# A change to a kernel

A Trainium2 kernel in raw Bass. Each change is traced through the code before it is run; then its result is given, and at the end why.

## The inputs

From the reference program:

~~~python
D_MODEL = 1024
BATCH = 1
SEQ = 1024
DEPTH = 2
DEC_BATCH = 8
DEC_SEQ = 8
PAST_LEN = 4096
PAGE_SIZE = 128
HEAD_DIM = 64
GMLP_HEADS = 8
GMLP_WIDTH = GMLP_HEADS * HEAD_DIM
CHUNK = 128
ATTN_HEADS = 8
KV_HEADS = 2
GQA_GROUP = ATTN_HEADS // KV_HEADS
ATTN_WIDTH = ATTN_HEADS * HEAD_DIM
KV_WIDTH = KV_HEADS * HEAD_DIM
WINDOW = 128
ROPE_THETA = 10000.0
MIX_WIDTH = GMLP_WIDTH + ATTN_WIDTH
IN_WIDTH = 2 * GMLP_WIDTH + ATTN_WIDTH + 2 * KV_WIDTH
D_FF = 2816
CONV_WIDTH = 3
LN_EPS = 1e-5
DEEPNORM_ALPHA = (2.0 * DEPTH) ** 0.25
DEEPNORM_BETA = (8.0 * DEPTH) ** -0.25
NEG_INF = -1e30
kernel_name = "hybrid_gmlp_swa_sink_convffn_deepnorm_step"
_drawn_inputs = setup_inputs
def setup_inputs(seed: int = 0) -> dict:
    key = jax.random.key(seed)
    ks = jax.random.split(key, 24)
    def nrm(k, shape, scale):
        return jax.random.normal(k, shape, jnp.float32) * scale
    return {
        "x_prompt": nrm(ks[0], (BATCH, SEQ, D_MODEL), 1.0),
        "x_sample": nrm(ks[1], (DEC_BATCH, DEC_SEQ, D_MODEL), 1.0),
        "cache_swa_k": nrm(ks[2], (DEPTH, DEC_BATCH, WINDOW, KV_HEADS, HEAD_DIM), 1.0),
        "cache_swa_v": nrm(ks[3], (DEPTH, DEC_BATCH, WINDOW, KV_HEADS, HEAD_DIM), 1.0),
        "cache_conv": nrm(ks[4], (DEPTH, DEC_BATCH, CONV_WIDTH - 1, 2 * D_FF), 1.0),
        "w_in": nrm(ks[5], (DEPTH, D_MODEL, IN_WIDTH), D_MODEL ** -0.5),
        "gmlp_ln_g": 1.0 + nrm(ks[6], (DEPTH, GMLP_HEADS, HEAD_DIM), 0.02),
        "gmlp_ln_b": nrm(ks[7], (DEPTH, GMLP_HEADS, HEAD_DIM), 0.02),
        "w_spatial": nrm(ks[8], (DEPTH, GMLP_HEADS, CHUNK, CHUNK), 0.5 * CHUNK ** -0.5),
        "b_spatial": 1.0 + nrm(ks[9], (DEPTH, GMLP_HEADS, CHUNK), 0.02),
        "attn_sinks": nrm(ks[10], (DEPTH, ATTN_HEADS), 0.5),
        "w_out": nrm(ks[11], (DEPTH, MIX_WIDTH, D_MODEL), MIX_WIDTH ** -0.5 * DEEPNORM_BETA),
        "ln1_g": 1.0 + nrm(ks[12], (DEPTH, D_MODEL), 0.02),
        "ln1_b": nrm(ks[13], (DEPTH, D_MODEL), 0.02),
        "w_up": nrm(ks[14], (DEPTH, D_MODEL, 2 * D_FF), D_MODEL ** -0.5),
        "conv_w": nrm(ks[15], (DEPTH, CONV_WIDTH, 2 * D_FF), CONV_WIDTH ** -0.5),
        "conv_b": nrm(ks[16], (DEPTH, 2 * D_FF), 0.02),
        "w_down": nrm(ks[17], (DEPTH, D_FF, D_MODEL), D_FF ** -0.5 * DEEPNORM_BETA),
        "ln2_g": 1.0 + nrm(ks[18], (DEPTH, D_MODEL), 0.02),
        "ln2_b": nrm(ks[19], (DEPTH, D_MODEL), 0.02),
    }
def setup_inputs(seed=0):
    import zlib
    import numpy as np
    out = dict(_drawn_inputs(seed))
    spreads = {}
    factors = {'gmlp_ln_g': 2.733,
     'gmlp_ln_b': 2.867,
     'b_spatial': 8.0,
     'attn_sinks': 8.0,
     'conv_b': 6.132}
    for name, (base, spread) in spreads.items():
        noise = np.random.default_rng([zlib.crc32(name.encode()), seed]).standard_normal(out[name].shape)
        drawn = base * np.exp(spread * noise) if base else spread * noise
        out[name] = __import__('jax').numpy.asarray(drawn.astype(out[name].dtype))
    for name, factor in factors.items():
        out[name] = (out[name] * factor).astype(out[name].dtype)
    return out
~~~

## The kernel

This version passes the check below. Parts that the changes do not touch are left out, as marked.

~~~python
from contextlib import ExitStack
import numpy as np
import concourse.bass as bass
from concourse import mybir
F32 = mybir.dt.float32
F32R = mybir.dt.float32r
ACT = mybir.ActivationFunctionType
ALU = mybir.AluOpType
AX = mybir.AxisListType
P = 128
D, SEQ, DEPTH, DB, DS = 1024, 1024, 2, 8, 8
HD, HEADS, KV, WINDOW, PAST = 64, 8, 2, 128, 4096
DFF = 2816
NS = DB * DS
T = SEQ + NS
KD = D // P
HK = KD // 2
NB = SEQ // P
HT = SEQ // 2
# ... lines 20 to 35 left out
NTOK = NB + 1
# ... lines 37 to 42 left out
OUTU = len(G3) * KD
WIO = INT + OUTU
# ... lines 45 to 62 stand in the diff
X_AT = {62: 0, 64: 1, 68: 2, 70: 3, 72: 8}
C0 = HS - 2
# ... lines 65 to 73 left out
def tokens(t):
    return P if t < NB else NS
# ... lines 76 to 78 left out
        at = 1 if b == 0 else GM_V * (b - 1) + 5
    elif step == GM_V:
        at = GM_V * (b + 1) + (0 if last else 1)
    elif step <= 4 or last:
        at = GM_V * b + step
    else:
        at = GM_V * b + step + 1
    return n0 * GM_V + at
def slot_of(t):
    return CORD.index(t) % 3
def ln_n(l, t):
    return 2 * l * NTOK + CORD.index(t)
def z_n(l, t):
    return l * (NTOK + len(BY_POOL)) + CORD.index(t)
def bn_n(l, t):
    return l * (NTOK + len(STATS)) + CORD.index(t)
def ln2_n(l, t):
    return (2 * l + 1) * NTOK + DORD.index(t)
# ... lines 97 to 103 stand in the diff
    return l * NEGS + 2 * KP + len(KGRP) * which + g
def group_of(k):
    return min(k // 4, 2)
def x_n(l, t):
    return l * NTOK + (DORD.index(t) if l else t)
def s_n(l, t, half):
    return l * (NTOK + len(STATS)) + NTOK + STATS.index((t, half))
def c_n(l, t):
    return l * NTOK + CORD.index(t)
# ... lines 113 to 140 left out
def trunk(nc, x_prompt, x_sample, cache_k, cache_v, cache_conv, w_in, gmlp_g, gmlp_b, w_spatial,
# ... lines 142 to 145 left out
    with ctx:
        base = 16512
        cursor = [base]
        def at(name, shape, off, dt=F32):
            return nc.alloc_sbuf_tensor_at(name, shape, dt, offset=off)
# ... lines 151 to 162 left out
        ident = new("ident", [P, P])
        zero2 = new("zero2", [P, 2])
# ... lines 165 to 184 left out
        ring_off = cursor[0]
        cursor[0] += 4 * 4096
        x_off = cursor[0]
        f_off = x_off + 2 * KD * T * 4
# ... lines 189 to 259 left out
        w21 = at("w21", [P, KP, HT], d_off + 32768)
        w12 = at("w12", [P, KP, HT], raw_off)
# ... lines 262 to 267 stand in the diff
        rz_top, rz_bot = at("rz_top", [P, 4, D], f_off), at("rz_bot", [P, 4, D], r_off)
        rzd = [rz_top[:, t, :] for t in range(4)] + [rz_bot[:, t, :] for t in range(4)] + [at("rzd8", [P, D], ring_off + 10240)]
        gain = [at("gain0", [P, D], x_off + 64512), at("gain1", [P, D], ring_off + 6144), at("gain2", [P, D], r_off + 16384),
                at("gain3", [P, D], mask_off)]
        assert r_off + 5 * 4096 <= h_off + 13 * 4352
        bst = at("bst", [P, NTOK, 12], mask_off + 4096)
        mv2 = at("mv2", [P, NTOK, 2], mask_off + 4544)
        rst2 = at("rst2", [P, NTOK, 1], mask_off + 4640)
        nmr2 = at("nmr2", [P, NTOK, 1], mask_off + 4704)
# ... lines 277 to 281 left out
        ps = ctx.enter_context(nc.psum_tensor("ps", [P, 8, 512], F32))
        S = {}
# ... lines 284 to 319 left out
            return "d_tile", 4 * (l * NP + p) + 4
# ... lines 321 to 354 left out
        def half_of(t, half):
            return rzd[t][0:tokens(t), HT * half:HT * half + HT]
# ... lines 357 to 368 left out
        def half(f, which, h):
# ... lines 370 to 402 left out
        def _(sp):
# ... lines 404 to 454 left out
            def first_gains(l):
                for n in range(2):
                    sp.dma_start(gain[n][:], (ln1_g, ln1_b)[n][l].partition_broadcast(P)).then_inc(S["gain_landed"], 16)
# ... lines 458 to 537 left out
            def body(l):
# ... lines 539 to 581 left out
                sp.dma_start(o_gv[l].rearrange("b t h d -> (b t) (h d)"), cb[0:NS, :]).then_inc(S["gv_out"], 16)
# ... lines 583 to 638 left out
                for f in range(FT):
# ... lines 640 to 652 left out
                        act_rows(l, f - 1)
                    if f >= RB + 2 and f % RB == 2:
# ... lines 655 to 663 stand in the diff
                    if s == 5:
                        z_back(l, NB)
# ... lines 666 to 706 left out
        def _(pool):
            pool.memset(zero2[:], 0.0)
            pool.memset(epsT[:], EPS).then_inc(S["pad_ok"], 1)
            def lo_in(l, j):
                slot = j % 4
                pool.wait_ge(S["w_hi"], l * WIO + j + 1)
                pool.tensor_tensor(wl[j % 2][:], wraw[slot // 2][:, :, 128 * (slot % 2):128 * (slot % 2) + 128],
                                   wh[j % 2][:].bitcast(F32), ALU.subtract).then_inc(S["w_lo"], 1)
            def lo_out(l, c):
# ... lines 716 to 719 left out
                pool.tensor_tensor(rl[c % 2][:], wrow[(c + 2) % 4][:], rh[c % 2][:].bitcast(F32), ALU.subtract).then_inc(S["w_lo"], 1)
            def rotate(l, b):
# ... lines 722 to 732 left out
                pool.tensor_tensor(swq[p][:], swq[p][:], sinT[:, cols].unsqueeze(1).to_broadcast([P, 4, P]), ALU.mult).then_inc(S["q_rot"], 1)
                pool.wait_ge(S["q_rot"], 3 * n + 2)
                pool.tensor_tensor(qr[p][:], qr[p][:], swq[p][:], ALU.add).then_inc(S["q_rot"], 1)
            def lo_up(l, f, b):
                pool.wait_ge(S["u_hi"], 7 * (l * FT + f) + SPLIT.index(b) + 1)
                pool.tensor_tensor(bl[b][:], block_of(f, b), bh[b][:].bitcast(F32), ALU.subtract).then_inc(S["u_lop"], 1)
            def sum_up(l, f, b):
# ... lines 740 to 744 left out
                elif b == B_S2:
                    pool.wait_ge(S["u_lop"], lo_n(l, f, B_11))
                    pool.wait_ge(S["u_sum"], n + 1)
                    pool.tensor_tensor(a11, a21, a11, ALU.subtract).then_inc(S["u_sum"], 1)
                elif b == B_S4:
                    pool.wait_ge(S["u_lop"], lo_n(l, f, B_12))
                    pool.wait_ge(S["u_sum"], n + 2)
                    pool.tensor_tensor(a12, a12, a11, ALU.subtract).then_inc(S["u_sum"], 1)
                else:
                    pool.wait_ge(S["u_lov" if f else "u_lop"], lo_n(l, f, B_22))
                    pool.tensor_tensor(a22, a22, a11, ALU.subtract).then_inc(S["u_sum"], 1)
            def act_add(l, k, i):
# ... lines 757 to 761 left out
                elif i == 1:
# ... lines 763 to 765 left out
                    pool.dma_start(e_scr[k, :, 1:3, :], hg[1][:, HT:2 * HT].unsqueeze(1).to_broadcast([P, 2, HT]),
# ... lines 767 to 769 left out
                    pool.wait_ge(S["adds1"], 16 * (n + 1))
                    pool.dma_start(f_scr[k], e_scr[k, :, 2, :], accum_op=ALU.add).then_inc(S["adds2"], 16)
# ... lines 772 to 802 stand in the diff
                tile, block, c = {T_1: (w11, 0, HT), T_2: (w22, 1, HT), T_3: (w12, 0, HT), T_4: (w21, 1, 0)}[which]
                pool.wait_ge(S["neg"], neg_t(l, which, g) + 1)
                after(pool, f"wadd{g}", 16 * (4 * l + which))
                src = w_down[l].rearrange("(k two p) n -> two p k n", two=2, p=P)[block][:, k0:k1, c:c + HT]
                pool.dma_start(tile[:, k0:k1, :], src, accum_op=ALU.add).then_inc(S[f"wadd{g}"], 16)
            def gained(l, t):
                n, q = l * len(BY_POOL) + BY_POOL.index(t), tokens(t)
                rz = rzd[t][0:q, :]
# ... lines 811 to 818 stand in the diff
                for j in range(2, 4):
                    lo_in(l, j)
                if l:
                    pool.wait_ge(S["d_tile"], l * 4 * NP)
# ... lines 823 to 856 left out
                for f in range(1, FT):
# ... lines 858 to 863 left out
                    if f >= 5 and f % 2:
                        act_add(l, (f - 5) // 2, 2)
# ... lines 866 to 893 stand in the diff
                    lo_in(l + 1, 1)
# ... lines 895 to 900 left out
        def _(act):
            def hi_in(l, j):
# ... lines 903 to 911 left out
                act.activation(wh[j % 2][:], wraw[slot // 2][:, :, 128 * (slot % 2):128 * (slot % 2) + 128],
                               ACT.Copy).then_inc(S["w_hi"], 1)
            def hi_out(l, c):
# ... lines 915 to 920 left out
                    act.wait_ge(S[name], count)
# ... lines 922 to 929 stand in the diff
                k0, k1, t0, t1 = M_OPS[op]
# ... lines 931 to 942 left out
                act.activation(m_part(op, 0), mix[:, k0:k1, P * t0:P * t0 + tokens(t0) * (t1 - t0)], ACT.Copy).then_inc(S["m_hi"], 1)
            def deviation(l, t):
                i, q = slot_of(t), tokens(t)
                act.wait_ge(S["ln_ag"], ln_n(l, t) + 1)
                act.activation(rst[0:q, i, :], mv[0:q, i, 1:2], ACT.Sqrt, bias=epsT[0:q, 0:1]).then_inc(S["ln_sd"], 1)
            def normal(l, t):
                i, q = slot_of(t), tokens(t)
                act.wait_ge(S["ln_nm"], z_n(l, t) + 1)
                act.activation(rzc[i][0:q, :], rzc[i][0:q, :], ACT.Identity, scale=rst[0:q, i, :],
                               bias=nmr[0:q, i, :]).then_inc(S["ln_z"], 1)
# ... lines 953 to 958 left out
            def operand_hi(l, t, part):
# ... lines 960 to 968 left out
                if t < HK:
                    act.activation(ba[:, 0:8, HS + P * t:HS + P * t + P], mix[:, :, rows_of(t)], ACT.Copy).then_inc(S["xo_hi"], 1)
                elif t in C3[2] and part == 0:
                    act.wait_ge(S["t_sum"], ts_n(l, t, 1))
                    act.activation(bt[:, 4:12, first_cols(t)].rearrange("p (a k) c -> p a k c", k=HK), tsum_of(t), ACT.Copy).then_inc(S["xo_hi"], 1)
                elif t in C3[2]:
# ... lines 975 to 979 left out
                    act.activation(hi, src, ACT.Copy).then_inc(S["xo_hi"], 1)
                elif t < NB and part < 2:
                    cols, q = first_cols(t), 8 * part
                    act.wait_ge(S["t_sum"], ts_n(l, t, 1 + 2 * part))
                    act.activation(bt[:, 4 + q:12 + q, cols], btf[:, 24 + q:32 + q, cols], ACT.Copy).then_inc(S["xo_hi"], 1)
                elif t < NB:
                    act.activation(bt[:, 0:4, P * (t - HK):P * (t - HK) + P], mix[:, HK:KD, rows_of(t)], ACT.Copy).then_inc(S["xo_hi"], 1)
                elif part == 0:
                    act.activation(ba[:, 0:8, 0:HS], mix[:, :, SEQ:SEQ + HS], ACT.Copy).then_inc(S["xo_hi"], 1)
# ... lines 989 to 993 left out
                else:
                    act.activation(bt[:, 0:4, HT:HW_], mix[:, HK:KD, SEQ + HS:T], ACT.Copy).then_inc(S["xo_hi"], 1)
# ... lines 996 to 1023 left out
            def moves(l, f):
# ... lines 1025 to 1035 left out
                act.activation(x[:, :, C0:HS], zero2[:].unsqueeze(1).to_broadcast([P, 2, 2]), ACT.Copy).then_inc(S["up_in"], 1)
# ... lines 1037 to 1054 left out
            def negated(l, k, which):
                act.wait_ge(S["prod"], l * FT + 2 * k + which + 1)
                after(act, ("adds0", "f_out")[which], 16 * (l * KP + k))
                act.activation(hx[:, which, :], hg[which][:, 0:HT], ACT.Copy, scale=-1.0).then_inc(S["neg"], 1)
            def weight_neg(l, which, g):
                k0, k1 = KGRP[g]
                if which == T_1:
                    act.wait_ge(S["d_lo"], 2 * (l * NST + KP * P_1 + k1 - 1) + 1)
                    out, src = w11, w12[:, 4:8, :] if g == 0 else w11[:, k0:k1, :]
                elif which == T_2:
                    act.wait_ge(S["d_lo"], 2 * (l * NST + KP * P_3 + k1 - 1) + 1)
# ... lines 1066 to 1070 left out
                else:
                    act.wait_ge(S["d_lo"], 2 * (l * NST + KP * P_2 + k1 - 1) + 1)
                    act.wait_ge(S[f"wadd{g}"], 16 * (4 * l + T_2 + 1))
                    out, src = w21, w22[:, k0:k1, :]
                act.activation(out[:, k0:k1, :], src, ACT.Copy, scale=-1.0).then_inc(S["neg"], 1)
# ... lines 1076 to 1078 left out
            def down_hi(l, s):
# ... lines 1080 to 1083 left out
                elif p in (P_2, P_3):
                    act.wait_ge(S[f"wb{group_of(k)}"], wb_count(l, p == P_3, group_of(k)))
                else:
                    act.wait_ge(S[f"wadd{group_of(k)}"], 16 * (4 * l + {P_5: T_1, P_6: T_2, P_7: T_3, P_4: T_4}[p] + 1))
# ... lines 1088 to 1092 left out
                act.activation(dh[s % 3][:], right_of(s), ACT.Copy).then_inc(S["d_hi"], 1)
            def act_hi(l, s):
                act.wait_ge(S[f"ar_landed{s % 4}"], ar_count(l, s))
                act.activation(ah[s % 3][:], araw[s % 4][:], ACT.Copy).then_inc(S["d_hi"], 1)
            def sample_hi(l, n):
# ... lines 1098 to 1101 left out
                act.activation(smp[:, f0:f1:2, 0:NS].rearrange("p f (b t) -> p f b t", t=DS),
                               sraw[:, f0:f1:2, :].rearrange("p f (b t) -> p f b t", t=2 + DS)[:, :, :, 2:2 + DS], ACT.Copy).then_inc(S["sm_hi"], 1)
            def scaled_gains(l):
# ... lines 1105 to 1114 stand in the diff
                act.activation(rst2[0:q, t, :], mv2[0:q, t, 1:2], ACT.Sqrt, bias=epsT[0:q, 0:1]).then_inc(S["ln_sd"], 1)
# ... lines 1116 to 1122 stand in the diff
                    if p == 6 and c == 0 and l:
                        act.wait_ge(S["y_out_end"], 16 * 4 * l)
# ... lines 1125 to 1127 left out
                    e = act.activation(hT[:, t, a:b], ps[:, 3 * (p % 2) + c, 0:b - a], ACT.Gelu if t < 4 else ACT.Copy)
# ... lines 1129 to 1155 left out
                def zu_evac(u):
                    z, (a, b) = u // 3, CHS[l][u % 3]
                    act.wait_ge(S["in_done"], l * 3 * INT + 30 + u + 1)
                    act.activation(hT[:, T_ZU + z, a:b], ps[:, u % 2, 0:b - a], ACT.Copy).then_inc(S["zu_ev"], 1)
# ... lines 1160 to 1175 left out
                for b in range(NB):
# ... lines 1177 to 1188 left out
                    for hf in range(2):
                        for sl in range(2):
# ... lines 1191 to 1194 left out
                            act.activation(dst, src, ACT.Copy).then_inc(S["a_ptev"], 1)
# ... lines 1196 to 1286 left out
                for s in range(NST):
# ... lines 1288 to 1297 left out
                        scaled_gains(l)
                        sample_hi(l, 2)
# ... lines 1300 to 1307 stand in the diff
                        weight_neg(l, T_2, (26, 30, 33).index(s))
                    elif s in (36, 38, 40):
# ... lines 1310 to 1321 stand in the diff
                    hi_in(l + 1, 0)
                    hi_in(l + 1, 1)
                deviation2(l, 4)
                deviation2(l, 5)
                normal2(l, 5)
                deviation2(l, 6)
                deviation2(l, 7)
            act.wait_ge(S["pad_ok"], 1)
            for l in range(DEPTH):
                body(l)
        @block.vector
        def _(dve):
            def x_lo(l, t):
                dve.wait_ge(S["x_hi"], x_n(l, t) + 1)
                src = x_bank(l, t).rearrange("p b (k t) -> p b k t", t=P)[:, :, :, 0:tokens(t)]
                dst, hi = (x[:, :, rows_of(t)].rearrange("p (b k) t -> p b k t", b=2) for x in (xl, xh))
                dve.tensor_tensor(dst, src, hi.bitcast(F32), ALU.subtract).then_inc(S["x_lo"], 1)
            def m_lo(l, op):
                k0, k1, t0, t1 = M_OPS[op]
                dve.wait_ge(S["m_hi"], len(M_OPS) * l + op + 1)
                dve.tensor_tensor(m_part(op, 1), mix[:, k0:k1, P * t0:P * t0 + tokens(t0) * (t1 - t0)],
                                  m_part(op, 0).bitcast(F32), ALU.subtract).then_inc(S["m_lo"], 1)
            def joined_rz(l, t):
                i, q = slot_of(t), tokens(t)
                dve.wait_ge(S[f"rz_landed{i}"], 16 * ((4 if i == 0 else 3) * l + CORD.index(t) // 3 + 1))
# ... lines 1347 to 1354 left out
            def moments(l, t):
# ... lines 1356 to 1361 left out
                dve.bn_aggr(out=mv[0:q, i, :], in_=bnst[0:q, i, :]).then_inc(S["ln_ag"], 1)
# ... lines 1363 to 1365 left out
            def scaled(l, t):
                n, i, q = ln_n(l, t), slot_of(t), tokens(t)
                dve.wait_ge(S["ln_sd"], n + 1)
                dve.reciprocal(rst[0:q, i, :], rst[0:q, i, :]).then_inc(S["ln_rs"], 1)
                dve.wait_ge(S["ln_rs"], n + 1)
                dve.tensor_scalar(nmr[0:q, i, :], mv[0:q, i, 0:1], rst[0:q, i, :], -1.0, ALU.mult, ALU.mult).then_inc(S["ln_nm"], 1)
            def sample_part(l, n, half, bank):
# ... lines 1373 to 1405 stand in the diff
                q = tokens(t)
                dve.wait_ge(S["ln_bn"], max(s_n(l, t, 0), s_n(l, t, 1)) + 1)
                dve.bn_aggr(out=mv2[0:q, t, :], in_=bst[0:q, t, :]).then_inc(S["ln_ag"], 1)
            def scaled2(l, t):
# ... lines 1410 to 1418 stand in the diff
                dve.scalar_tensor_tensor(out=rz, in0=rz, scalar=mv2[:, t, 0:1], in1=gain[2][:], op0=ALU.subtract, op1=ALU.mult)\
                    .then_inc(S["n_yd"], 1)
                dve.wait_ge(S["ln_rs"], n + 1)
                dve.wait_ge(S["n_yd"], m + 1)
                dve.scalar_tensor_tensor(out=rz, in0=rz, scalar=rst2[:, t, :], in1=gain[3][:], op0=ALU.mult, op1=ALU.add)\
# ... lines 1424 to 1430 left out
            def first_sums(l, t):
# ... lines 1432 to 1434 left out
                dve.tensor_tensor(out[:, 0], mix[:, 0:HK, right], mix[:, 0:HK, left], ALU.subtract).then_inc(S["t_sum"], 1)
                dve.wait_ge(S["t_sum"], ts_n(l, t, 0))
                dve.tensor_tensor(out[:, 1], mix[:, HK:KD, right], out[:, 0], ALU.subtract).then_inc(S["t_sum"], 1)
            def third_sum(l):
                right = slice(HT + P, SEQ)
                dve.tensor_tensor(btf[:, 32:36, P:HT], mix[:, HK:KD, right], mix[:, 0:HK, right], ALU.subtract).then_inc(S["t_sum"], 1)
            def fourth_sum(l):
                dve.wait_ge(S["xo_lo"], xo_n(l, C3[2][2], 0))
                dve.tensor_tensor(btf[:, 36:40, P:HT], mix[:, HK:KD, P - HS:HT - HS], btf[:, 36:40, P:HT], ALU.subtract).then_inc(S["t_sum"], 1)
            def operand_sums(l, t):
# ... lines 1445 to 1449 left out
                for side, (cols, right, left) in enumerate(sides):
# ... lines 1451 to 1457 left out
                    dve.tensor_tensor(t1, b12, b11, ALU.subtract).then_inc(S["t_sum"], 1)
                    dve.wait_ge(S["t_sum"], n)
                    dve.tensor_tensor(t2, b22, t1, ALU.subtract).then_inc(S["t_sum"], 1)
                    dve.wait_ge(S["t_sum"], n + 1)
                    dve.tensor_tensor(t4, b21, t2, ALU.subtract).then_inc(S["t_sum"], 1)
                    dve.tensor_tensor(t3, b22, b12, ALU.subtract).then_inc(S["t_sum"], 1)
# ... lines 1464 to 1581 left out
            def body(l):
# ... lines 1583 to 1839 left out
                for s in range(NST):
# ... lines 1841 to 1854 left out
                    elif s == 8:
                        sample_lo(l, 3)
# ... lines 1857 to 1862 stand in the diff
                        for i in range(2):
                            join(l, J_C11, 2 * (s - 22) + i)
                    elif 24 <= s < 29:
                        stats(l, TOP[s - 24], 0)
                    elif s == 32:
                        sample_part(l, 2, 1, P_SAMP[P_3])
                    elif s in (33, 34):
# ... lines 1870 to 1907 stand in the diff
                    join(l, J_C21, t - 4)
                    stats(l, t, 0)
                    moments2(l, t)
                scaled2(l, 4)
                scaled2(l, 5)
                dve.wait_ge(S["gain_landed"], 64 * (l + 1))
# ... lines 1914 to 1928 left out
        def _(pe):
# ... lines 1930 to 1936 left out
            def turn_x(l, t):
# ... lines 1938 to 1943 left out
                else:
                    if t in BY_POOL:
                        pe.wait_ge(S["n_yp"], 16 * ((l - 1) * len(BY_POOL) + BY_POOL.index(t) + 1))
                    else:
                        pe.wait_ge(S["n_yd"], 2 * ((l - 1) * len(BY_DVE) + BY_DVE.index(t)) + 2)
# ... lines 1949 to 1955 stand in the diff
                e.then_inc(S["x_tr"], 1)
            def turn_z(l, t):
                n, q = c_n(l, t), tokens(t)
                pe.wait_ge(S["ln_z"], z_n(l, t) + 1)
# ... lines 1960 to 1969 left out
            def body(l):
# ... lines 1971 to 2272 left out
                def down_tile(s, i):
                    p, k = divmod(s, KP)
                    if k == 0:
                        if p == P_1:
# ... lines 2277 to 2280 left out
                        elif p == P_2:
                            if i == 0:
                                pe.wait_ge(S["rows_ev"], (l + 1) * NRB)
# ... lines 2284 to 2303 stand in the diff
                        e.then_inc(S["d_used"], 1)
                def down_samples(s):
                    p, k = divmod(s, KP)
                    f = 2 * k + (p in (P_2, P_3))
                    if k == 0:
# ... lines 2309 to 2317 stand in the diff
                                             stop=(k == KP - 1 and m == 1))
                    e.then_inc(S["d_samp" if k == KP - 1 else "d_used"], 1)
                def down_step(s, tiles=(0, 1, 2, 3)):
                    p, k = divmod(s, KP)
                    if p in P_SAMP and k == KP - 1:
# ... lines 2323 to 2346 left out
def constants():
    half = HD // 2
# ... lines 2349 to 2363 left out
    ident = np.eye(P, dtype=np.float32)
# ... lines 2365 to 2389 left out
~~~

## The check

Each version is built for the chip and then run in the instruction-level simulator with its race detector on. The run must end, and the outputs must be finite and agree with the reference within bounds. A version can fail by a data race, a semaphore race, a deadlock, NaN or inf, wrong values, a read of memory that it has not written, or a refusal by the build. The simulator fills memory that was never written with NaN and refuses most reads of bytes that still belong to an earlier tile.

## Change 1, to the kernel above

~~~diff
--- before.py
+++ after.py
@@ -45,18 +45,19 @@
 KP = FT // 2
 NP = 7
 NST = NP * KP
-P_1, P_2, P_3, P_6, P_5, P_7, P_4 = range(NP)
+P_1, P_2, P_3, P_5, P_6, P_7, P_4 = range(NP)
 PX, PY, PZ = [6, 7, 2, 5], [3, 4, 0, 1], [2, 5, 6, 7]
-P_BANKS = {P_1: PX, P_2: PY, P_3: PX, P_6: PY, P_5: PX, P_7: PY, P_4: PZ}
-P_SAMP = {P_1: PY[3], P_2: PX[0], P_3: PY[0], P_5: PY[0]}
-J_S1, J_S2, J_C11, J_S3, J_P3, J_U2, J_S5, J_VT, J_VB, J_C22, J_P7, J_C21, JOINS = 0, 4, 6, 10, 12, 16, 20, 22, 26, 30, 34, 38, 42
+P_BANKS = {P_1: PX, P_2: PY, P_3: PX, P_5: PY, P_6: PX, P_7: PY, P_4: PZ}
+P_SAMP = {P_1: PY[3], P_2: PX[0], P_3: PY[0], P_5: PX[0]}
+J_S1, J_P1, J_S2, J_C11, J_S3, J_P3, J_S5, J_VT, J_VB, J_P6, J_U2, J_U3, J_C21, JOINS = 0, 4, 8, 10, 14, 16, 20, 22, 26, 30, 34, 38, 42, 46
 DORD = [0, 1, 2, 3, 8, 4, 5, 6, 7]
 TOP = [0, 1, 2, 3, 8]
 BY_POOL = [0, 1, 2, 3, 8, 5]
 BY_DVE = [4, 6, 7]
 STATS = [(t, 0) for t in TOP] + [(t, 1) for t in DORD] + [(t, 0) for t in DORD[5:]]
 RESID = [8, 0, 1, 2, 3, 4, 5, 6, 7]
-R_8, R_TOP, R_P1, R_BOT, R_U2T, R_U2B, R_U2C, RADDS = 1, 2, 3, 4, 5, 6, 7, 7
+R_P1T, R_U3B, R_U3C, RADDS = 1, 2, 3, 3
+P1_EV = 6
 KGRP = [(0, 4), (4, 8), (8, KP)]
 T_1, T_2, T_3, T_4 = range(4)
 NEGS = 2 * KP + 4 * len(KGRP)
@@ -97,7 +98,7 @@
 def z2_n(l, t):
     return l * (NTOK + len(BY_POOL)) + NTOK + BY_POOL.index(t)
 def xp_n(l, t):
-    return l * len(RESID) + RESID.index(t)
+    return l * (len(RESID) + 1) + 1 + RESID.index(t)
 def neg_a(l, k, which):
     return l * NEGS + 2 * k + which
 def neg_t(l, which, g):
@@ -262,6 +263,9 @@
         w11 = at("w11", [P, KP, HT], x_off)
         w22 = at("w22", [P, KP, HT], x_off + 22528)
         p1 = at("p1", [P, 4, HT], x_off + 45056)
+        un = at("un", [P, 4, T], x_off)[:, :, HT:2 * HT]
+        identr = at("identr", [P, P], f_off + 16384, F32R)
+        dbh, dbl = at("dbh", [P, HT], ring_off + 14336, F32R), at("dbl", [P, HT], ring_off + 6144, F32R)
         smp = at("smp", [P, FT, 2 * NS], x_off + 53248, F32R)
         sraw = at("sraw", [P, FT, DB * (2 + DS)], raw_off)
         r_off = d_off + 32768 + 22528
@@ -655,9 +659,9 @@
                         conv_rows(l, f // RB - 1)
                 sp.wait_ge(S["u_p"], 7 * (l + 1) * FT)
                 first_blocks(l, 2, 4, 7)
+                first_gains(l)
                 act_block(l, 4)
                 first_blocks(l, 3, 7, KP)
-                first_gains(l)
                 down_block(l, 0)
                 for s in range(5, NST):
                     act_block(l, s)
@@ -772,31 +776,22 @@
             def residual(l, t):
                 rz, q = rzd[t][0:tokens(t), :], tokens(t)
                 if t == NB:
-                    pool.wait_ge(S["gain_ok"], 2 * (l + 1))
+                    pool.wait_ge(S["gain_ok"], 4 * l + 2)
                 pool.wait_ge(S[zb_of(t)], zb_count(l, t))
                 pool.tensor_tensor(rz, rz, gain[0][0:q, :], ALU.mult).then_inc(S["xp"], 1)
+                if t == NB:
+                    pool.wait_ge(S["xp"], xp_n(l, NB))
+                    pool.tensor_tensor(rz, rz, gain[1][0:q, :], ALU.add).then_inc(S["xp"], 1)
             def residual_add(l, which):
                 n = RADDS * l + which
                 after(pool, "radd", 16 * (n - 1))
-                p1s = p1[:]
-                if which == R_8:
-                    pool.wait_ge(S["xp"], xp_n(l, NB) + 1)
-                    out, src = rzd[NB][0:NS, :], gain[1][0:NS, :]
-                elif which in (R_TOP, R_BOT):
-                    out = rz_top if which == R_TOP else rz_bot
-                    pool.wait_ge(S["xp"], xp_n(l, 3 if which == R_TOP else 7) + 1)
-                    out, src = out[:], gain[1][:].unsqueeze(1).to_broadcast([P, 4, D])
-                elif which == R_P1:
-                    pool.wait_ge(S["p1_ev"], 4 * (l + 1))
-                    out, src = rz_top[:, :, 0:HT], p1s
-                else:
-                    pool.wait_ge(S["joins"], JOINS * l + J_U2 + 4)
-                    if which == R_U2T:
-                        pool.wait_ge(S["joins"], JOINS * l + J_P3 + 4)
-                        out = rz_top[:, :, HT:D]
-                    else:
-                        out = rz_bot[:, :, HT:D] if which == R_U2B else rz_bot[:, :, 0:HT]
-                    src = p1s
+                if which == R_P1T:
+                    pool.wait_ge(S["p1_ev"], P1_EV * l + 4)
+                    pool.wait_ge(S["xp"], xp_n(l, 3) + 1)
+                    out, src = rz_top[:, :, HT:D], p1[:]
+                else:
+                    pool.wait_ge(S["joins"], JOINS * l + J_U3 + 4)
+                    out, src = rz_bot[:, :, HT:D] if which == R_U3B else rz_bot[:, :, 0:HT], un
                 pool.dma_start(out, src, accum_op=ALU.add).then_inc(S["radd"], 16)
             def weight_add(l, which, g):
                 k0, k1 = KGRP[g]
@@ -811,8 +806,9 @@
                 if t == 0:
                     pool.wait_ge(S["gain_landed"], 64 * (l + 1))
                 pool.wait_ge(S["ln_z"], z2_n(l, t) + 1)
-                pool.tensor_tensor(rz, rz, gain[2][0:q, :], ALU.mult).then_inc(S["n_ym"], 1)
-                pool.wait_ge(S["n_ym"], n + 1)
+                if t not in TOP:
+                    pool.tensor_tensor(rz, rz, gain[2][0:q, :], ALU.mult).then_inc(S["n_ym"], 1)
+                    pool.wait_ge(S["n_ym"], l + 1)
                 after(pool, "n_yp", 16 * n)
                 pool.dma_start(rz, gain[3][0:q, :], accum_op=ALU.add).then_inc(S["n_yp"], 16)
             def body(l):
@@ -866,28 +862,31 @@
                     sum_up(l, f, B_S3)
                 act_add(l, KP - 2, 1)
                 residual(l, NB)
-                residual_add(l, R_8)
                 act_add(l, KP - 2, 2)
                 act_add(l, KP - 1, 0)
-                for t in range(4):
-                    residual(l, t)
+                residual(l, 0)
                 act_add(l, KP - 1, 1)
-                residual_add(l, R_TOP)
+                residual(l, 1)
                 weight_add(l, T_1, 0)
+                residual(l, 2)
                 act_add(l, KP - 1, 2)
-                residual_add(l, R_P1)
+                residual(l, 3)
                 weight_add(l, T_1, 1)
+                residual_add(l, R_P1T)
                 weight_add(l, T_1, 2)
-                for t in range(4, NB):
-                    residual(l, t)
-                residual_add(l, R_BOT)
-                for which in (T_2, T_3, T_4):
-                    for g in range(len(KGRP)):
-                        weight_add(l, which, g)
-                for which in (R_U2T, R_U2B, R_U2C):
-                    residual_add(l, which)
+                for g in range(len(KGRP)):
+                    weight_add(l, T_2, g)
+                    residual(l, 4 + g)
+                weight_add(l, T_3, 0)
+                residual(l, 7)
+                weight_add(l, T_3, 1)
+                weight_add(l, T_3, 2)
+                for g in range(len(KGRP)):
+                    weight_add(l, T_4, g)
                 for t in TOP:
                     gained(l, t)
+                residual_add(l, R_U3B)
+                residual_add(l, R_U3C)
                 if l < DEPTH - 1:
                     pool.wait_ge(S["y_out_top"], 16 * 5 * (l + 1))
                     lo_in(l + 1, 0)
@@ -922,8 +921,8 @@
                 act.activation(rh[c % 2][:], wrow[(c + 2) % 4][:], ACT.Copy).then_inc(S["w_hi"], 1)
             def x_hi(l, t):
                 act.wait_ge(S["x_tr"], x_n(l, t) + 1)
-                if l and t == 0:
-                    act.wait_ge(S["radd"], 16 * RADDS * l)
+                if l and t in (0, 4):
+                    act.wait_ge(S["radd"], 16 * (RADDS * (l - 1) + (R_U3C if t else R_P1T)))
                 src = x_bank(l, t).rearrange("p b (k t) -> p b k t", t=P)[:, :, :, 0:tokens(t)]
                 act.activation(xh[:, :, rows_of(t)].rearrange("p (b k) t -> p b k t", b=2), src, ACT.Copy).then_inc(S["x_hi"], 1)
             def m_hi(l, op):
@@ -1105,10 +1104,10 @@
                 act.wait_ge(S["gain_landed"], 64 * l + 32)
                 for n in range(2):
                     act.activation(gain[n][:], gain[n][:], ACT.Copy, scale=ALPHA).then_inc(S["gain_ok"], 1)
-            def first_out(l):
-                for i in range(4):
-                    act.wait_ge(S["d_tile"], 4 * (l * NP + P_1) + i + 1)
-                    act.activation(p1[:, i, :], ps[:, PX[i], :], ACT.Copy).then_inc(S["p1_ev"], 1)
+                act.activation(identr[:], ident[:], ACT.Copy).then_inc(S["gain_ok"], 1)
+            def row_hi(l):
+                act.wait_ge(S["p1_ev"], P1_EV * l + 5)
+                act.activation(dbh[:], gain[1][:, HT:D], ACT.Copy).then_inc(S["gain_ok"], 1)
             def deviation2(l, t):
                 q = tokens(t)
                 act.wait_ge(S["ln_ag"], ln2_n(l, t) + 1)
@@ -1116,7 +1115,9 @@
             def normal2(l, t):
                 q = tokens(t)
                 act.wait_ge(S["ln_nm"], z2_n(l, t) + 1)
-                act.activation(rzd[t][0:q, :], rzd[t][0:q, :], ACT.Identity, scale=rst2[0:q, t, :], bias=nmr2[0:q, t, :]).then_inc(S["ln_z"], 1)
+                act.wait_ge(S["ln_rs"], ln2_n(l, t) + 1)
+                bias = zero2[0:q, 0:1] if t in TOP else nmr2[0:q, t, :]
+                act.activation(rzd[t][0:q, :], rzd[t][0:q, :], ACT.Identity, scale=rst2[0:q, t, :], bias=bias).then_inc(S["ln_z"], 1)
             def body(l):
                 def evac_in(p, c):
                     t, (a, b) = ORDER[p], CHS[l][c]
@@ -1300,8 +1301,8 @@
                     elif s == 8:
                         sample_hi(l, 3)
                         weight_neg(l, T_1, 0)
-                    elif s == 10:
-                        first_out(l)
+                    elif s == 16:
+                        row_hi(l)
                     elif s in (12, 15):
                         weight_neg(l, T_1, s // 3 - 3)
                     elif s in (26, 30, 33):
@@ -1310,12 +1311,11 @@
                         weight_neg(l, T_3, s // 2 - 18)
                     elif s in (41, 42, 44):
                         weight_neg(l, T_4, (41, 42, 44).index(s))
-                    elif 58 <= s < 63:
-                        if s < 62:
+                    elif 58 <= s < 65:
+                        if s >= 60:
+                            normal2(l, TOP[s - 60])
+                        if s < 63:
                             deviation2(l, TOP[s - 58])
-                        if s == 61:
-                            deviation2(l, NB)
-                        normal2(l, TOP[s - 58])
                     if l < DEPTH - 1 and s in X_AT:
                         x_hi(l + 1, X_AT[s])
                 if l < DEPTH - 1:
@@ -1373,33 +1373,53 @@
                 k = JOINS * l + (J_S1 + (0 if half else 2), J_S2, J_S3, J_S5)[n]
                 dve.wait_ge(S["d_samp"], 4 * l + n + 1)
                 rz = half_of(NB, half)
-                dve.wait_ge(S["radd"], 16 * (RADDS * l + R_8))
+                dve.wait_ge(S["xp"], xp_n(l, NB) + 1)
                 if n:
                     dve.wait_ge(S["joins"], JOINS * l + {1: J_S1 + 4, 2: J_S1 + 2, 3: J_S3 + 2}[n])
                 for i in range(2):
                     if i:
                         dve.wait_ge(S["joins"], k + 1)
                     dve.tensor_tensor(rz, rz, ps[NS * i:NS * i + NS, bank, :], ALU.add).then_inc(S["joins"], 1)
+            def first_out(l, i):
+                dve.wait_ge(S["d_tile"], 4 * (l * NP + P_1) + i + 1)
+                dve.tensor_tensor(p1[:, i, :], ps[:, PX[i], :], gain[1][:, 0:HT], ALU.add).then_inc(S["p1_ev"], 1)
+            def row_step(l):
+                dve.tensor_tensor(gain[1][:, HT:D], gain[1][:, HT:D], gain[1][:, 0:HT], ALU.subtract).then_inc(S["p1_ev"], 1)
+            def row_lo(l):
+                dve.wait_ge(S["gain_ok"], 4 * (l + 1))
+                dve.tensor_tensor(dbl[:], gain[1][:, HT:D], dbh[:].bitcast(F32), ALU.subtract).then_inc(S["p1_ev"], 1)
+            def first_join(l, i):
+                dve.wait_ge(S["p1_ev"], P1_EV * l + i + 1)
+                dve.wait_ge(S["xp"], xp_n(l, i) + 1)
+                rz = half_of(i, 0)
+                dve.tensor_tensor(rz, rz, p1[:, i, :], ALU.add).then_inc(S["joins"], 1)
             def join(l, j, i):
                 p, t, half = {J_C11: (P_2, i, 0), J_P3: (P_3, i, 1), J_VT: (P_5, i, 1), J_VB: (P_5, 4 + i, 1),
-                              J_C22: (P_7, 4 + i, 1), J_P7: (P_7, 4 + i, 0), J_C21: (P_4, 4 + i, 0)}[j]
+                              J_P6: (P_6, i, 1), J_C21: (P_4, 4 + i, 0)}[j]
                 dve.wait_ge(S["d_tile"], 4 * (l * NP + p) + i + 1)
-                if j in (J_C22, J_C21):
-                    dve.wait_ge(S["joins"], JOINS * l + {J_C22: J_VB, J_C21: J_P7}[j] + i + 1)
-                else:
-                    dve.wait_ge(S["radd"], 16 * (RADDS * l + {J_C11: R_P1, J_P3: R_TOP, J_VT: R_U2T, J_VB: R_U2B, J_P7: R_U2C}[j]))
+                if j in (J_C11, J_VT, J_P6):
+                    dve.wait_ge(S["joins"], JOINS * l + {J_C11: J_P1, J_VT: J_P3, J_P6: J_VT}[j] + i + 1)
+                elif j == J_VB:
+                    dve.wait_ge(S["xp"], xp_n(l, t) + 1)
+                else:
+                    dve.wait_ge(S["radd"], 16 * (RADDS * l + {J_P3: R_P1T, J_C21: R_U3C}[j]))
                 rz = half_of(t, half)
                 dve.tensor_tensor(rz, rz, ps[:, P_BANKS[p][i], :], ALU.subtract if j == J_P3 else ALU.add).then_inc(S["joins"], 1)
             def second(l, i):
                 dve.wait_ge(S["d_tile"], 4 * (l * NP + P_6) + i + 1)
-                dve.wait_ge(S["radd"], 16 * (RADDS * l + R_P1))
-                dve.tensor_tensor(p1[:, i, :], p1[:, i, :], ps[:, PY[i], :], ALU.add).then_inc(S["joins"], 1)
+                dve.tensor_tensor(un[:, i, :], p1[:, i, :], ps[:, PX[i], :], ALU.add).then_inc(S["joins"], 1)
+            def third(l, i):
+                dve.wait_ge(S["d_tile"], 4 * (l * NP + P_7) + i + 1)
+                dve.wait_ge(S["joins"], JOINS * l + J_U2 + i + 1)
+                dve.tensor_tensor(un[:, i, :], un[:, i, :], ps[:, PY[i], :], ALU.add).then_inc(S["joins"], 1)
             def stats(l, t, half):
                 q = tokens(t)
                 if t == NB:
                     dve.wait_ge(S["joins"], JOINS * l + (J_S5 if half else J_S2) + 2)
-                else:
-                    j = (J_VT if half else J_C11) if t < 4 else J_C22 if half else J_C21
+                elif half and t >= 4:
+                    dve.wait_ge(S["radd"], 16 * (RADDS * l + R_U3B))
+                else:
+                    j = (J_P6 if half else J_C11) if t < 4 else J_C21
                     dve.wait_ge(S["joins"], JOINS * l + j + t % 4 + 1)
                 dve.bn_stats(out=bst[0:q, t, 6 * half:6 * half + 6], in_=half_of(t, half)).then_inc(S["ln_bn"], 1)
             def moments2(l, t):
@@ -1410,9 +1430,16 @@
                 n, q = ln2_n(l, t), tokens(t)
                 dve.wait_ge(S["ln_sd"], n + 1)
                 dve.reciprocal(rst2[0:q, t, :], rst2[0:q, t, :]).then_inc(S["ln_rs"], 1)
-                if t in BY_POOL:
+                if t in BY_POOL and t not in TOP:
                     dve.wait_ge(S["ln_rs"], n + 1)
                     dve.tensor_scalar(nmr2[0:q, t, :], mv2[0:q, t, 0:1], rst2[0:q, t, :], -1.0, ALU.mult, ALU.mult).then_inc(S["ln_nm"], 1)
+            def spread(l, t):
+                q = tokens(t)
+                rz = rzd[t][0:q, :]
+                dve.wait_ge(S["ln_ag"], ln2_n(l, t) + 1)
+                dve.wait_ge(S["gain_landed"], 64 * (l + 1))
+                dve.scalar_tensor_tensor(out=rz, in0=rz, scalar=mv2[0:q, t, 0:1], in1=gain[2][0:q, :], op0=ALU.subtract, op1=ALU.mult)\
+                    .then_inc(S["ln_nm"], 1)
             def gained(l, t):
                 n, m = ln2_n(l, t), 2 * (l * len(BY_DVE) + BY_DVE.index(t))
                 rz = rzd[t][:]
@@ -1857,6 +1884,17 @@
                     elif s == 10:
                         sample_part(l, 0, 1, P_SAMP[P_1])
                         sample_part(l, 0, 0, P_SAMP[P_1])
+                        first_out(l, 0)
+                        first_out(l, 1)
+                    elif s == 11:
+                        first_out(l, 2)
+                        first_out(l, 3)
+                    elif s == 12:
+                        row_step(l)
+                    elif 16 <= s < 20:
+                        first_join(l, s - 16)
+                        if s == 18:
+                            row_lo(l)
                     elif s == 21:
                         sample_part(l, 1, 0, P_SAMP[P_2])
                     elif s in (22, 23):
@@ -1870,38 +1908,37 @@
                         for i in range(2):
                             join(l, J_P3, 2 * (s - 33) + i)
                     elif s == 43:
+                        sample_part(l, 3, 1, P_SAMP[P_5])
+                    elif 44 <= s < 48:
+                        for i in range(2):
+                            join(l, J_VT if s < 46 else J_VB, 2 * (s % 2) + i)
+                    elif s == 55:
                         for i in range(4):
-                            second(l, i)
-                    elif s == 54:
-                        sample_part(l, 3, 1, P_SAMP[P_5])
-                    elif s in (55, 56):
-                        for i in range(2):
-                            join(l, J_VT, 2 * (s - 55) + i)
-                    elif s in (57, 58):
-                        for i in range(2):
-                            stats(l, 2 * (s - 57) + i, 1)
-                            moments2(l, 2 * (s - 57) + i)
-                        if s == 58:
-                            scaled2(l, 0)
-                    elif s == 59:
-                        stats(l, NB, 1)
-                        moments2(l, NB)
-                        scaled2(l, 1)
-                    elif s in (60, 61):
-                        scaled2(l, s - 58)
-                        for i in range(2):
-                            join(l, J_VB, 2 * (s - 60) + i)
-                        if s == 61:
-                            scaled2(l, NB)
-                    elif s == 65:
-                        for i in range(4):
-                            join(l, J_C22, i)
+                            join(l, J_P6, i)
+                    elif s == 56:
+                        second(l, 0)
+                        second(l, 1)
+                    elif s == 57:
+                        for t in range(2):
+                            stats(l, t, 1)
+                            moments2(l, t)
+                    elif 58 <= s < 64:
+                        if s >= 59:
+                            scaled2(l, TOP[s - 59])
+                        if s < 63:
+                            spread(l, TOP[s - 58])
+                        if s < 61:
+                            stats(l, TOP[s - 56], 1)
+                            moments2(l, TOP[s - 56])
+                        if s == 63:
+                            second(l, 2)
+                            second(l, 3)
                     elif s == 66:
                         for i in range(4):
-                            join(l, J_P7, i)
-                    elif s in (67, 69):
+                            third(l, i)
+                    elif s in (71, 73):
                         for i in range(2):
-                            stats(l, 4 + s - 67 + i, 1)
+                            stats(l, 4 + s - 71 + i, 1)
                     if l < DEPTH - 1 and s in X_AT:
                         x_lo(l + 1, X_AT[s])
                 for t in (4, 5):
@@ -1949,7 +1986,7 @@
                     if t in (1, 6, 7, 8):
                         pe.wait_ge(S["x_lo"], l * NTOK + {1: 1, 8: 3, 6: 6, 7: 7}[t])
                     else:
-                        pe.wait_ge(S["joins"], JOINS * (l - 1) + {0: J_VB + 2, 2: J_P7 + 2, 3: J_P7 + 4, 4: J_C21 + 2, 5: J_C21 + 4}[t])
+                        pe.wait_ge(S["joins"], JOINS * (l - 1) + {0: J_U2 + 2, 2: J_U3 + 2, 3: J_U3 + 4, 4: J_C21 + 2, 5: J_C21 + 4}[t])
                     src = rzd[t]
                 for k in range(KD):
                     e = pe.transpose(bank[:, k // 4, P * (k % 4):P * (k % 4) + q], src[0:q, P * k:P * k + P], ident[0:q, 0:q])
@@ -2284,20 +2321,25 @@
                             elif i == 3:
                                 pe.wait_ge(S["joins"], JOINS * l + J_S1 + 4)
                         elif p == P_3:
-                            pe.wait_ge(S["p1_ev"], 4 * l + i + 1)
+                            pe.wait_ge(S["p1_ev"], P1_EV * l + i + 1)
                             if i == 0:
                                 pe.wait_ge(S["joins"], JOINS * l + J_S2 + 2)
                         else:
-                            j = {P_6: J_C11, P_5: J_P3, P_7: J_U2, P_4: J_VB}[p]
+                            j = {P_5: J_C11, P_6: J_P3, P_7: J_VB, P_4: J_U2}[p]
                             pe.wait_ge(S["joins"], JOINS * l + j + (4 if p == P_4 else i + 1))
-                            if i == 0 and p in (P_6, P_7):
-                                pe.wait_ge(S["joins"], JOINS * l + (J_S3 if p == P_6 else J_S5) + 2)
+                            if i == 0 and p in (P_5, P_6):
+                                pe.wait_ge(S["joins"], JOINS * l + (J_S3 if p == P_5 else J_S5) + 2)
                             if p == P_4 and l < DEPTH - 1 and i == 2:
                                 pe.wait_ge(S["x_lo"], (l + 1) * NTOK + 2)
                     lh_, ll_, rh_, rl_ = ah[s % 3][:, P * i:P * i + P], al[s % 3][:, P * i:P * i + P], dh[s % 3][:], dl[s % 3][:]
                     fresh, final = k == 0, k == KP - 1
                     for m, (lhs, rhs) in enumerate(((lh_, rh_), (lh_, rl_), (ll_, rh_))):
                         e = nc.tensor.matmul(ps[:, P_BANKS[p][i], :], lhs, rhs, start=(fresh and m == 0), stop=(final and m == 2))
+                    if p == P_5 and k == 2:
+                        if i == 0:
+                            pe.wait_ge(S["p1_ev"], P1_EV * (l + 1))
+                        for rhs in (dbh, dbl):
+                            e = nc.tensor.matmul(ps[:, P_BANKS[p][i], :], identr[:], rhs[:], start=False, stop=False)
                     if final:
                         e.then_inc(S["d_tile"], 1)
                     elif i == 3 and p not in P_SAMP:
@@ -2309,9 +2351,9 @@
                         if p == P_1:
                             pe.wait_ge(S["u_c12"], (l + 1) * FT)
                         elif p == P_2:
-                            pe.wait_ge(S["p1_ev"], 4 * l + 1)
+                            pe.wait_ge(S["p1_ev"], P1_EV * l + 1)
                         else:
-                            pe.wait_ge(S["joins"], JOINS * l + (J_C11 if p == P_3 else J_U2) + 1)
+                            pe.wait_ge(S["joins"], JOINS * l + (J_C11 if p == P_3 else J_P3) + 1)
                     pe.wait_ge(S["sm_lo"], 4 * l + (1 + f % 2 if f < 20 else f - 17))
                     for m, rhs in enumerate((dh[s % 3], dl[s % 3])):
                         e = nc.tensor.matmul(ps[:, P_SAMP[p], :], smp[:, f, :], rhs[:], start=(k == 0 and m == 0),
~~~

### Trace

1. Hunks in order.
- Constants: passes P_5 and P_6 change places; `P_BANKS` and `P_SAMP` follow (P_5 on PY, P_6 on PX, P_5's samples on PX[0]). The joins table is renumbered (`JOINS` 46), `RADDS` is 3, and `P1_EV` is 6.
- `xp_n`: 10 counts per layer.
- Allocation: `un`, `identr`, `dbh` and `dbl` alias existing regions.
- SP: `first_gains` moves up.
- Pool: `residual`, `residual_add`, `gained` and the body order change.
- ACT: `x_hi` waits, `identr` copy, `row_hi`, `normal2` bias and the schedule change.
- DVE: `first_out` moves here. `row_step`, `row_lo`, `first_join`, `third` and `spread` are new; `join`, `second`, `stats`, `scaled2` and the schedule change.
- PE: `turn_x` waits, bank waits for P_5, P_6, P_7 and P_4, and two identity matmuls in P_5.

2. Does the `joins` numbering match DVE issue order?
- s=10 gives S1 0..3, s=16..19 P1 4..7, s=21 S2 8..9, and s=22,23 C11 10..13.
- s=32 gives S3 14..15, s=33,34 P3 16..19, and s=43 S5 20..21.
- s=44,45 give VT 22..25, with `2 * (s % 2) + i` = 0,1 then 2,3. s=46,47 give VB 26..29.
- s=55 gives P6 30..33, s=56 U2 34,35, s=63 U2 36,37, and s=66 U3 38..41. C21 takes 42..45.

All agree with the table.

3. `xp`: layer 0's token 8 multiply is count 1, and the pool waits `xp_n(l, NB)` = 1. The add is count 2, and `sample_part` waits 2. Token 0 is count 3 = `xp_n(0,0)+1`. Layer 1 starts from 10. These hold.

4. Gain rows. `first_out` reads gain[1] with no `gain_ok` wait. The preceding `sample_part` on the same DVE queue waited for `xp` 2, which the pool raised after `gain_ok` reached 4l+2. `row_step` rewrites gain[1] columns HT:D. The pool's last read of them is that same `xp` increment, so it is ordered.

5. `dbl` is at ring_off+6144, 2048 bytes, the lower half of gain[1]. `row_lo` writes it after waiting `gain_ok` 4(l+1). `row_hi` raised that count after `p1_ev` 6l+5, which `row_step` raised, so the readers of the lower half are finished. `dbh` takes ring_off+14336..16384, just past rzd8's end at 14336. Other users of those bytes, and of f_off+16384 for `identr`, are in omitted lines. In `gain_ok`, two gains, `identr` and `dbh` make 4 per layer.

6. Identity matmuls: s=35 is P_5 with k=2. PE waits for `p1_ev` 6(l+1), and `row_lo` is the sixth increment. They use start=False in a group opened at k=0, on the same bank and whole width, so they accumulate. Both operands are F32R, and `dbh` plus `dbl` restores the row difference. ACT reaches `row_hi` at s=16 needing DVE's s=12, and DVE reaches `row_lo` at s=18. No cycle is visible.

7. Banks.
- P_5 on PY waits C11, the last reader of P_2's PY, and S3 for bank 3.
- P_6 on PX waits P3, and S5 for bank 6.
- P_7 on PY waits VB, the second reader of P_5.
- P_4 on PZ (2,5,6,7) waits J_U2+4, which exists by s=63, before P_4 begins at s=66.
- P_5's samples on bank 6 wait J_P3+1.

These are closed by the printed waits.

8. Normalisation. At s=58 `spread(0)` forms (x-mean)*g; at s=59 `scaled2(0)` runs; at s=60 `normal2(0)` multiplies by rst with bias 0 after `ln_rs`. The pool then adds gain[3]. For token 5 the old path remains with one `n_ym` per layer, and the wait is l+1. `spread` raises `ln_nm` in TOP order, indices 0..4 of BY_POOL, and token 5 is the sixth. The algebra and counts agree.

9. Lifetimes in the x region, in bytes from x_off. w11 is 0..22528, w22 22528..45056, p1 45056..53248, smp 53248..64512 and gain0 64512..68608. `f_off = x_off + 2 * KD * T * 4` gives two [P, 8, 1088] fp32 arrays of 34816 bytes each, which fill 0..69632. Their allocation lines are left out, but `xh` and `xl` are indexed `[:, :, rows_of(t)]`, and `un` is cut as [P,4,T] at x_off, columns 512..1023, exactly the columns of tokens 4..7 of the first array. The ACT wait for t=4 on `R_U3C` fits that aliasing. `un` rows are written from s=56, after w11's last use in P_5.

10. Does next-layer token 0 hit p1 while it is still needed? The second array begins at 34816 with rows of 4352 bytes. Token 0, columns 0..127, touches 512 bytes at 34816+4352k. k=3 gives 47872..48384, in p1 tile 1 (47104..49152). k=4 gives 52224..52736, in p1 tile 3 (51200..53248), columns 256..383. Whichever of `xh` and `xl` is second, those bytes are written for t=0.

11. When? `X_AT` has 62:0. In layer 0, PE's `turn_x(1, 0)` waits J_U2+2 = 36, reached at s=56. Of `radd`, `x_hi(1, 0)` waits only for 16*(0+1), the R_P1T DMA's read. The old wait for all of the layer's radds is gone. DVE runs `x_lo(l + 1, 0)` at the end of s=62, and that needs `x_hi` done.

12. The last reader of p1 is `second`: `un[:, i, :], p1[:, i, :], ps[:, PX[i], :]`. `second(0)` and `second(1)` run at s=56, before the overwrite. `second(2)` and `second(3)` run under `if s == 63`, after `x_lo(1, 0)` on the same queue. Tile 2 (49152..51200) misses token 0's pieces. Tile 3 does not: columns 256..383 now hold token 0's transposed activation, high or low part, instead of P_1's product. Token 1's pieces come at s=64, later.

13. Is this a race or wrong data? If `xl` is second, DVE itself writes before it reads. If `xh` is second, `x_lo` waits for `x_hi`, and `second(3)` follows it. Either way the order is fixed and the value is finite. `third(0, 3)` adds P_7 to it, R_U3B and R_U3C add it to both halves of rz_bot tile 3, and token 7 of layer 0 is wrong in 256 columns. Its layer norm and all of layer 1 for it follow. Layer 1 makes no such overwrite.

14. Remaining places. `third` at s=66 reads and writes `un`, untouched by tokens 0..3 and 8. `x_hi` for token 4 waits R_U3C. `stats` at s=71 waits R_U3B, which the pool issues after TOP's `gained`, fed by ACT s=60..64. No cycle appears. R_U3B adds into rz_bot columns HT:D after VB, by the `joins` count.

15. Weighing: counts, banks and waits mostly close. The p1 tile 3 overwrite is fixed by program order in layer 0 and depends only on the two x arrays filling their region as its size says. The forecast is a run that ends with finite outputs that disagree with the reference. Less likely is a race in omitted users of the aliased ring or f_off bytes.

Verdict before the run: it gives wrong values (chance of passing: 17 in 100).

### Result

The version failed with a data race.

~~~text
RaceCondition: Single-core race (core 0)
READ(p1_174) without proper synchronization with prior op WRITE(xl_103) which is DVE instruction #985, but this READ is only synchronized with DVE instructions through #979.
Prior Instruction I-9292 : DVE TensorTensor wait:S[x_hi]>=10 out=[dt.float32r@xl_103_set:[[8704, 128], [1088, 8], [1, 128]]] in=[dt.float32@ps_set+3072:[[4096, 128], [1, 1024]], dt.float32@xh_102_set:[[8704, 128], [1088, 8], [1, 128]]] op=AluOpType.subtract  update:S[x_lo]++1
Current Instruction I-9302 : DVE TensorTensor wait:S[d_tile]>=20 out=[dt.float32@un_175_set+3776:[[4352, 128], [1, 512]]] in=[dt.float32@p1_174_set+1536:[[2048, 128], [1, 512]], dt.float32@ps_set+2560:[[4096, 128], [1, 512]]] op=AluOpType.add  update:S[joins]++1
~~~

## Trying a fix

Step 12 found it; step 13 wrongly trusted program order. `x_hi` 10 marks `x_lo(1, 0)`; `p1_174` offset 1536 and `d_tile` 20 mark `second(0, 3)`. The repair needs all four `second` calls before `turn_x(1, 0)`, whose wait must cover four.

~~~diff
--- before.py
+++ after.py
@@ -1917,6 +1917,6 @@
                             join(l, J_P6, i)
                     elif s == 56:
-                        second(l, 0)
-                        second(l, 1)
+                        for i in range(4):
+                            second(l, i)
                     elif s == 57:
                         for t in range(2):
@@ -1931,7 +1931,4 @@
                             stats(l, TOP[s - 56], 1)
                             moments2(l, TOP[s - 56])
-                        if s == 63:
-                            second(l, 2)
-                            second(l, 3)
                     elif s == 66:
                         for i in range(4):
@@ -1987,5 +1984,5 @@
                         pe.wait_ge(S["x_lo"], l * NTOK + {1: 1, 8: 3, 6: 6, 7: 7}[t])
                     else:
-                        pe.wait_ge(S["joins"], JOINS * (l - 1) + {0: J_U2 + 2, 2: J_U3 + 2, 3: J_U3 + 4, 4: J_C21 + 2, 5: J_C21 + 4}[t])
+                        pe.wait_ge(S["joins"], JOINS * (l - 1) + {0: J_U2 + 4, 2: J_U3 + 2, 3: J_U3 + 4, 4: J_C21 + 2, 5: J_C21 + 4}[t])
                     src = rzd[t]
                 for k in range(KD):
~~~

All reads of `p1` now raise `joins` before PE turns token 0, and `x_tr` and `x_hi` carry that order to `x_lo`. The `joins` numbers keep their order, and the four calls need only P_6, which `join` at s=55 already awaited, so no new cycle arises. The remaining risk is a later fault hidden by this one, in the tail of layer 0 or in layer 1's reuse of the aliased bytes. Chance of passing: 77 in 100.

The patched version passed the check.

The run confirms that the earlier reads with the longer PE wait pass; it tested neither alone, and the patched version was not run on a chip. It cures the fault, giving up the delay of two `second` calls to s=63. "needs all four" is too strong: token 0 misses tile 2, as step 12 says. "All reads of `p1` now raise `joins`" is false: the R_P1T DMA raises `radd`, for which `x_hi` waits.

## Why change 1 failed

A buffer that aliases `xl` may be overwritten only after its last read, and an instruction that reads overwritten bytes must be ordered after the writer by a wait, its own or one earlier on its queue; when both run on one queue, that order still needs such a wait or an explicit drain between them. Before the change, `second` read `p1` at s=43, and `x_hi` waited for `RADDS * l` adds. A chip would compute wrong values: the overwrite precedes the last use of P_1's product, so a wait for the writer alone would leave them wrong.

The trace in hindsight. Step 12 found the pair. Step 13 then failed with "Either way the order is fixed and the value is finite": it took DVE program order as completion order. `second` waits only for `d_tile`, and nothing printed between the two instructions waits for the `x_lo` increment of token 0. The Trainium skill's VectorE page says AWS's compiler treats a same-engine read-after-write as needing a semaphore, and the check runs with a race detector. Those facts were enough to forecast a data race if `xl` is the array over `p1`, since a race is reported while the run goes on and wrong outputs only at its end. If `xh` were that array, the wait of `x_lo` on `x_hi` would order its write before the read, so "either way" was false only for `xl`, and the printed code does not say which array it is. Step 15 repeated the error with "fixed by program order". Its wrong-value consequence is the same fault, absent from the patched version. The message settles what step 10 left open: `xl` is the array over `p1`.

To carry over. When a change delays the last read of a buffer that a later layer's array overlaps, place the first overwrite and that read on the queue, then look for a semaphore between them even when both run on DVE. Where the overwrite comes first, forecast a race without such a wait or an explicit drain; even with one, a chip would compute wrong values.
